# A change to a kernel

A Trainium2 kernel in Tile for eight cores. Each change is traced through the code before it is run; then its result is given, and at the end why.

## The inputs

From the reference program:

~~~python
D_MODEL = 1024
BATCH = 1
SEQ = 2048
DEPTH = 2
HEAD_DIM = 64
ATTN_WIDTH = D_MODEL
N_Q_HEADS = ATTN_WIDTH // HEAD_DIM
N_KV_HEADS = N_Q_HEADS // 4
Q_PER_KV = N_Q_HEADS // N_KV_HEADS
KV_WIDTH = N_KV_HEADS * HEAD_DIM
WINDOW = 128
ATTN_BLOCK = 128
D_INNER = D_MODEL
SSM_HEAD_DIM = 64
N_SSM_HEADS = D_INNER // SSM_HEAD_DIM
N_SSM_GROUPS = 2
SSM_HEADS_PER_GROUP = N_SSM_HEADS // N_SSM_GROUPS
D_STATE = 128
CONV_WIDTH = 4
CHUNK = 128
CONV_CH = D_INNER + 2 * N_SSM_GROUPS * D_STATE
MIX_WIDTH = ATTN_WIDTH + D_INNER
IN_SPLITS = tuple(int(s) for s in np.cumsum([ATTN_WIDTH, KV_WIDTH, KV_WIDTH, ATTN_WIDTH, D_INNER, CONV_CH]))
IN_WIDTH = IN_SPLITS[-1] + N_SSM_HEADS
DEEPNORM_ALPHA = (2.0 * DEPTH) ** 0.25
DEEPNORM_BETA = (8.0 * DEPTH) ** -0.25
LN_EPS = 1e-5
RMS_EPS = 1e-5
kernel_name = "hybrid_swa_sink_ssd_deepnorm"
_drawn_inputs = setup_float32
def setup_float32(seed: int = 0) -> dict:
    key = jax.random.key(0)
    ks = jax.random.split(key, 12)
    f32 = jnp.float32
    x = jax.random.normal(ks[0], (BATCH, SEQ, D_MODEL), f32)
    w_in = jax.random.normal(ks[1], (DEPTH, D_MODEL, IN_WIDTH), f32) * D_MODEL ** -0.5
    conv_w = jax.random.normal(ks[2], (DEPTH, CONV_WIDTH, CONV_CH), f32) * CONV_WIDTH ** -0.5
    conv_b = jax.random.normal(ks[3], (DEPTH, CONV_CH), f32) * 0.02
    dt0 = jnp.exp(jax.random.uniform(ks[4], (DEPTH, N_SSM_HEADS), f32) * (jnp.log(0.1) - jnp.log(0.001)) + jnp.log(0.001))
    dt_bias = dt0 + jnp.log(-jnp.expm1(-dt0))
    a_log = jnp.log(jax.random.uniform(ks[5], (DEPTH, N_SSM_HEADS), f32, 1.0, 16.0))
    d_skip = 1.0 + 0.1 * jax.random.normal(ks[6], (DEPTH, N_SSM_HEADS), f32)
    ssm_norm_w = 1.0 + 0.02 * jax.random.normal(ks[7], (DEPTH, D_INNER), f32)
    sinks = jax.random.normal(ks[8], (DEPTH, N_Q_HEADS), f32)
    w_out = jax.random.normal(ks[9], (DEPTH, MIX_WIDTH, D_MODEL), f32) * (MIX_WIDTH ** -0.5 * DEEPNORM_BETA)
    ln_g = 1.0 + 0.02 * jax.random.normal(ks[10], (DEPTH, D_MODEL), f32)
    ln_b = 0.02 * jax.random.normal(ks[11], (DEPTH, D_MODEL), f32)
    return {"x": x, "w_in": w_in, "conv_w": conv_w, "conv_b": conv_b, "dt_bias": dt_bias,
            "a_log": a_log, "d_skip": d_skip, "ssm_norm_w": ssm_norm_w, "sinks": sinks,
            "w_out": w_out, "ln_g": ln_g, "ln_b": ln_b}
def setup_float32(seed=0):
    import zlib
    import numpy as np
    out = dict(_drawn_inputs(seed))
    spreads = {}
    factors = {'conv_b': 5.864, 'ssm_norm_w': 8.0, 'sinks': 67.087}
    for name, (base, spread) in spreads.items():
        noise = np.random.default_rng([zlib.crc32(name.encode()), seed]).standard_normal(out[name].shape)
        drawn = base * np.exp(spread * noise) if base else spread * noise
        out[name] = __import__('jax').numpy.asarray(drawn.astype(out[name].dtype))
    for name, factor in factors.items():
        out[name] = (out[name] * factor).astype(out[name].dtype)
    return out
def setup_inputs():
    return {k: jnp.asarray(v).astype(jnp.bfloat16) for k, v in setup_float32(0).items()}
~~~

## The kernel

This version passes the check below. Parts that the changes do not touch are left out, as marked.

~~~python
import numpy as np
import ml_dtypes
import concourse.bass as bass
import concourse.tile as tile
from concourse import mybir
F32 = mybir.dt.float32
BF16 = mybir.dt.bfloat16
U8 = mybir.dt.uint8
ALU = mybir.AluOpType
ACTF = mybir.ActivationFunctionType
AX = mybir.AxisListType
GROUPS = [list(range(8))]
ALPHA = (2.0 * 2) ** 0.25
NBUF = 8
MANUAL = {mybir.EngineType.PE}
def input_shard_spec():
    return {}
def _constants():
    p = np.arange(128)
    bf = ml_dtypes.bfloat16
# ... lines 21 to 30 left out
    core = np.zeros((8, 128, 8), np.float32)
    for k in range(8):
        core[k, :, 0] = 0.0 if k == 0 else 1.0
        core[k, :, 4] = 1.0e30 if k == 0 else 0.0
        for t in range(3):
            if k > 0:
                core[k, 3 * (k - 1) + t, 1 + t] = 1.0
    return {"cbf": cbf, "cf": cf, "core": core}
def kernel(tc, ins, outs):
    nc = tc.nc
    V, S, G, T, SY = nc.vector, nc.scalar, nc.gpsimd, nc.tensor, nc.sync
    cons = {k: nc.inline_tensor(v, name="c_" + k) for k, v in _constants().items()}
    x, w_in, w_out = ins["x"], ins["w_in"], ins["w_out"]
    out = outs[0]
    from contextlib import ExitStack
    with ExitStack() as st:
        cp = st.enter_context(tc.sbuf_pool(name="const", bufs=1))
        wp = st.enter_context(tc.sbuf_pool(name="wts", bufs=NBUF))
        lp = st.enter_context(tc.sbuf_pool(name="layer", bufs=1))
        sp = st.enter_context(tc.sbuf_pool(name="work", bufs=2))
        pmm = st.enter_context(tc.psum_pool(name="pmm", bufs=4))
        psS = st.enter_context(tc.psum_pool(name="psS", bufs=1))
        ptp = st.enter_context(tc.psum_pool(name="ptp", bufs=2))
        pid_s = SY.partition_id()
        pid_g = G.partition_id()
        def mm_tile():
            return pmm.tile([128, 512], F32, name="mm", tag="mm")
        def tp_tile():
            return ptp.tile([128, 1024], BF16, name="tp", tag="tp")
        xtok = [lp.tile([128, 1024], BF16, name=f"xtok{b}", tag=f"xtok{b}") for b in range(2)]
        for b in range(2):
            SY.dma_start(out=xtok[b][:], in_=x[0, bass.ds(pid_s * 256 + 128 * b, 128), :])
        cbf = cp.tile([128, 512], BF16, name="cbf")
        S.dma_start(out=cbf[:], in_=cons["cbf"][:, :])
        cf = cp.tile([128, 512], F32, name="cf")
        S.dma_start(out=cf[:], in_=cons["cf"][:, :])
        dist = cf[:, 0:128]
# ... lines 68 to 76 stand in the diff
            i = wnext[0]
            if i >= len(WCH):
                return
            wnext[0] += 1
            l, c0 = WCH[i]
            if c0 >= 0:
                t = wp.tile([128, 8, 512], BF16, name="w", tag="w")
                src = w_in[l, :, c0:c0 + 512].rearrange("(k p) c -> p k c", p=128)
                n = 8 // parts
                for q in range(parts):
                    SY.dma_start(out=t[:, q * n:(q + 1) * n, :], in_=src[:, q * n:(q + 1) * n, :])
            else:
                r0 = (-1 - c0) * 512
                t = wp.tile([128, 4, 1024], BF16, name="w", tag="w")
# ... lines 91 to 109 stand in the diff
            V.tensor_scalar(t[:], t[:], 0.5, None, ALU.mult)
            return t
        brow = load_brow(0)
        for _ in range(NBUF - 2):
            load_next()
# ... lines 115 to 124 stand in the diff
                for k in range(4):
                    G.affine_select(out=d[:, k * 12 + t0:k * 12 + t1, :],
                                    in_=cwb[:, l * 48 + k * 12 + t0:l * 48 + k * 12 + t1].unsqueeze(2)
                                    .to_broadcast([128, t1 - t0, 128]),
# ... lines 129 to 144 stand in the diff
            prev = lp.tile([128, 8, 128], BF16, name="prev", tag="prev")
            outs_ = [kvall, stin, prev]
            if l == 0:
                outs_.append(lp.tile([24, 1024], BF16, name="halo_n", tag="halo1"))
            cm = tc.collective(replica_groups=GROUPS, shared_outs=[t[:] for t in outs_], sems=len(outs_))
            return cm, cm.__enter__(), outs_
        def exchange(cc, i, dst, src, **how):
            inc = cc.remote_dma_broadcast_einops(dst[:], src, remote_sem=cc.sems[i], **how)
            cc.wait_inc(cc.sems[i], inc, acquire=[dst[:]])
        def v_project(l, xT, vsb, b):
            wkv = wtile[(l, 1024)]
            ps = mm_tile()
            for k in range(8):
                T.matmul(ps[:, 0:256], lhsT=xT[:, k, 4 + 128 * b:132 + 128 * b],
                         rhs=wkv[:, k, 256:512], start=k == 0, stop=k == 7)
            S.copy(vsb[:, b, :], ps[:, 0:256])
        def k_project(l, xT, kT, kTs):
            wkv = wtile[(l, 1024)]
            for kp in range(2):
                ps = mm_tile()
                for k in range(8):
                    T.matmul(ps[:, :256], lhsT=wkv[:, k, kp * 128:(kp + 1) * 128], rhs=xT[:, k, 4:260],
                             start=k == 0, stop=k == 7)
                V.tensor_copy(kT[:, kp, :], ps[:, :256])
                S.copy(kTs[64:128, kp, :], ps[0:64, :256])
                S.copy(kTs[0:64, kp, :], ps[64:128, :256])
        def zs_project(l, xT, gzs, b, n):
            wz = wtile[(l, 2560 + 512 * n)]
            ps = mm_tile()
            for k in range(8):
                T.matmul(ps[:], lhsT=xT[:, k, 4 + 128 * b:132 + 128 * b], rhs=wz[:, k, :],
                         start=k == 0, stop=k == 7)
# ... lines 177 to 213 stand in the diff
                t = lp.tile([128, 1024], BF16, name=tag, tag=tag)
                G.dma_start(out=t[:], in_=ins[nm][l].partition_broadcast(128))
                return t
            def bch(ap):
                return ap.unsqueeze(2).to_broadcast([128, 16, 64])
            def bc8(ap):
                return ap.unsqueeze(2).to_broadcast([128, 8, 64])
            def bc2(ap):
                return ap.unsqueeze(1).to_broadcast([128, 2, 16])
            kT = lp.tile([128, 2, 256], BF16, name="kT", tag="kT")
            kTs = lp.tile([128, 2, 256], BF16, name="kTs", tag="kTs")
            vsb = lp.tile([128, 2, 256], BF16, name="vsb", tag="vsb")
            gzs = lp.tile([128, 2, 1024], BF16, name="gzs", tag="gzs")
            if l == 0:
                v_project(l, xT, vsb, 0)
            else:
                v_project(l, xT, vsb, 0)
                zs_project(l, xT, gzs, 0, 0)
                zs_project(l, xT, gzs, 0, 1)
                ln_T_prev(1)
# ... lines 234 to 239 stand in the diff
            hm = lp.tile([128, 768], BF16, name="hm", tag="hm")
            G.tensor_copy(hm[:, 512:768], vsb[:, 1, :])
            G.tensor_copy(hm[:, 0:256].rearrange("p (a t) -> p a t", a=2), kT[:, :, 128:256])
            G.tensor_copy(hm[:, 256:512].rearrange("p (a t) -> p a t", a=2), kTs[:, :, 128:256])
            exchange(cc, 0, kvall, hm[:], repeat="R p f -> S p R f")
            if l == 1:
                diag = build_diag(1)
                brow = load_brow(1)
            wnb, lng, lnb = bcd("ssm_norm_w", "wnb"), bcd("ln_g", "lng"), bcd("ln_b", "lnb")
            diagD = lp.tile([128, 8, 128], BF16, name="diagD", tag="diagD")
            G.affine_select(out=diagD[:], in_=dcol[:, l, :].unsqueeze(2).to_broadcast([128, 8, 128]),
                            compare_op=ALU.is_equal, fill=0.0, base=0, pattern=[[0, 8], [-1, 128]],
                            channel_multiplier=1)
            wdt = wdt2[:, l]
            pd = mm_tile()
            for b in range(2):
                for k in range(8):
                    T.matmul(pd[:, b * 16:b * 16 + 16], lhsT=xT[:, k, 4 + 128 * b:132 + 128 * b], rhs=wdt[:, k, :],
                             start=k == 0, stop=k == 7)
            u = sp.tile([128, 2, 16], F32, name="u", bufs=1)
            V.tensor_tensor(u[:], pd[:, 0:32].rearrange("p (b h) -> p b h", b=2), bc2(bf[:, 0, l, :]), ALU.add)
            e1 = sp.tile([128, 2, 16], F32, name="e1", bufs=1)
            V.scalar_tensor_tensor(e1[:], u[:], -1.0, u[:], ALU.mult, ALU.min)
            S.activation(e1[:], e1[:], ACTF.Exp)
            S.activation(e1[:], e1[:], ACTF.Ln, bias=1.0)
            dt = lp.tile([128, 2, 16], F32, name="dt", tag="dt")
            V.scalar_tensor_tensor(dt[:], u[:], 0.0, e1[:], ALU.max, ALU.add)
            dA = lp.tile([128, 2, 16], F32, name="dA", tag="dA")
            V.tensor_tensor(dA[:], dt[:], bc2(ae[:, l, :]), ALU.mult)
            dAb = lp.tile([128, 2, 16], BF16, name="dAb", tag="dAb")
            V.tensor_copy(dAb[:], dA[:])
            ex = lp.tile([128, 3, 2, 16], F32, name="ex", tag="ex")
            ecs, dte, cdec = ex[:, 0], ex[:, 1], ex[:, 2]
            dd0 = lp.tile([128, 16], F32, name="dd0", tag="dd0")
            def cumsums():
                pc = mm_tile()
                for i in range(3):
                    T.matmul(pc[:, i * 32:(i + 1) * 32], lhsT=cf[:, 128 + i * 128:256 + i * 128],
                             rhs=dA[:].rearrange("p b h -> p (b h)"), start=True, stop=True)
                S.activation(ex[:].rearrange("p a b h -> p (a b h)"), pc[:, 0:96], ACTF.Exp)
                V.tensor_tensor(dd0[:], dte[:, 0, :], cdec[:, 1, :], ALU.mult)
# ... lines 281 to 287 stand in the diff
                else:
                    fb = sp.tile([128, 8], F32, name="fb", bufs=1)
                    V.tensor_scalar(fb[:], lnc[:, 8:16], flag, None, ALU.mult)
                    for k in range(8):
                        V.tensor_scalar(xT[:, k, 1:4], ph[:, k * 3:(k + 1) * 3], lnc[:, k:k + 1],
                                        fb[:, k:k + 1], ALU.mult, ALU.add)
            xsT = lp.tile([128, 8, 256], BF16, name="xsT", tag="xsT")
            bcT = lp.tile([128, 4, 256], BF16, name="bcT", tag="bcT")
            xrs = {}
            def xproj(c):
                wx = wtile[(l, 3584 + 512 * (c // 4))]
                ps = mm_tile()
                o = (c % 4) * 128
                for k in range(8):
                    T.matmul(ps[:, :259], lhsT=wx[:, k, o:o + 128], rhs=xT[:, k, 1:260],
                             start=k == 0, stop=k == 7)
                xr = sp.tile([128, 260], BF16, name="xr", bufs=3)
                S.copy(xr[:, 0:259], ps[:, :259])
                xrs[c] = xr
                if c % 4 == 3:
                    load_next()
            def xconv(c):
                xr = xrs.pop(c)
                pcv = mm_tile()
                T.matmul(pcv[:, :256], lhsT=brow[:, c * 128:(c + 1) * 128], rhs=ones[:], start=True, stop=False)
                for t in range(4):
                    T.matmul(pcv[:, :256], lhsT=diag[:, t * 12 + c, :], rhs=xr[:, t:t + 256],
                             start=False, stop=t == 3)
                th = sp.tile([128, 256], BF16, name="th", bufs=3)
                S.activation(th[:], pcv[:, :256], ACTF.Tanh)
                dst = xsT[:, c, :] if c < 8 else bcT[:, c - 8, :]
                V.scalar_tensor_tensor(dst, th[:], 1.0, pcv[:, :256], ALU.add, ALU.mult)
            qTs = [lp.tile([128, 4, 256], BF16, name=f"qT{kp}", tag=f"qT{kp}") for kp in range(2)]
            def q_tile(kp, g):
                wq = wtile[(l, 512 * kp)]
                ps = mm_tile()
                for k in range(8):
                    T.matmul(ps[:, :256], lhsT=wq[:, k, g * 128:(g + 1) * 128],
                             rhs=xT[:, k, 4:260], start=k == 0, stop=k == 7)
                S.activation(qTs[kp][:, g, :], ps[:, :256], ACTF.Copy, scale=-0.125)
                if g == 3:
                    load_next()
# ... lines 330 to 333 left out
            def att_a(kp, b, gp):
# ... lines 335 to 364 left out
                for s in range(2):
                    V.copy_predicated(Ss[s][:, :, 0:128], mask_u8, Ss[s][:, :, 128:256])
                    for gi in range(2):
# ... lines 368 to 372 left out
                        S.activation(P[:, i, :], pe[:, i, :], ACTF.Exp, bias=mx[:, j:j + 1], scale=-1.0,
                                     accum_out=sm[:, j:j + 1])
                acc[kp, b, gp] = P
            def att_b(kp, b, gp):
                P = acc.pop((kp, b, gp))
                tp = tp_tile()
                for i in range(4):
                    T.transpose(tp[:, i * 128:(i + 1) * 128], P[:, i, :], ident)
                tv = tp[:, 0:512].rearrange("p (i t) -> p i t", i=4)
                po = sp.tile([128, 4, 128], BF16, name="po")
                pp = sp.tile([128, 4, 128], BF16, name="pp")
                V.tensor_tensor(po[:], tv, le_b.unsqueeze(1).to_broadcast([128, 4, 128]), ALU.mult)
                V.tensor_tensor(pp[:], tv, gt_b.unsqueeze(1).to_broadcast([128, 4, 128]), ALU.mult)
                acc[kp, b, gp, 1] = (po, pp)
            an = {}
            def att_c(kp, b, gp):
                kv = 2 * kp + gp
                po, pp = acc.pop((kp, b, gp, 1))
                if gp == 0:
                    acc[kp, b, "av"] = mm_tile()
                av = acc[kp, b, "av"]
                vprev = (vsb[:, 0, kv * 64:(kv + 1) * 64] if b == 1
                         else kvh[:, 512 + kv * 64:512 + (kv + 1) * 64])
                for s in range(2):
                    for gi in range(2):
                        i, j = 2 * s + gi, 4 * gp + 2 * gi + s
                        o = av[:, j * 64:(j + 1) * 64]
                        T.matmul(o, lhsT=po[:, i, :], rhs=vsb[:, b, kv * 64:(kv + 1) * 64],
                                 start=True, stop=False)
                        T.matmul(o, lhsT=pp[:, i, :], rhs=vprev, start=False, stop=True)
                if gp == 1:
                    mx, sm = acc[kp, b]
                    es = sp.tile([128, 8], F32, name="es")
                    V.tensor_tensor(es[:], bf[:, 3, l, 8 * kp:8 * kp + 8], mx[:], ALU.add)
                    S.activation(es[:], es[:], ACTF.Exp)
# ... lines 408 to 414 stand in the diff
            gzt = {}
            def za_tile(kp, g):
                wz = wtile[(l, 1536 + 512 * kp)]
                if g == 0:
                    gzt[kp] = lp.tile([128, 4, 256], BF16, name=f"gz{kp}", tag=f"gz{kp}")
                ps = mm_tile()
                for k in range(8):
                    T.matmul(ps[:, :256], lhsT=wz[:, k, g * 128:(g + 1) * 128],
                             rhs=xT[:, k, 4:260], start=k == 0, stop=k == 7)
                th = sp.tile([128, 256], BF16, name="th", bufs=3)
                S.activation(th[:], ps[:, :256], ACTF.Tanh, scale=0.5)
                V.scalar_tensor_tensor(gzt[kp][:, g, :], th[:], 1.0, ps[:, :256], ALU.add, ALU.mult)
                if g == 3:
                    load_next()
            def gate(kp, b):
                tp = tp_tile()
                for g in range(4):
                    T.transpose(tp[:, g * 128:(g + 1) * 128],
                                an[kp, b][:, 2 * g:2 * g + 2, :].rearrange("p h d -> p (h d)"), ident)
                V.tensor_tensor(attT[kp][:, :, b * 128:(b + 1) * 128], tp[:, 0:512].rearrange("p (g t) -> p g t", g=4),
                                gzt[kp][:, :, b * 128:(b + 1) * 128], ALU.mult)
            xdt, btok = {}, {}
            def b_tok(c):
                tb = tp_tile()
                for g in range(2):
                    T.transpose(tb[:, g * 128:(g + 1) * 128], bcT[:, g, c * 128:(c + 1) * 128], ident)
                bt = sp.tile([128, 256], BF16, name="btok")
                S.copy(bt[:], tb[:, 0:256])
                btok[c] = bt
            def x_tok(c):
                tp = tp_tile()
                for k in range(8):
                    T.transpose(tp[:, k * 128:(k + 1) * 128], xsT[:, k, c * 128:(c + 1) * 128], ident)
                a = lp.tile([128, 16, 64], BF16, name=f"xdt{c}", tag=f"xdt{c}")
# ... lines 449 to 491 left out
            def decay_q(c, q4):
                hs = slice(q4 * 4, q4 * 4 + 4)
                R = sp.tile([128, 4, 128], BF16, name="R", tag="R", bufs=2)
                G.affine_select(out=R[:], in_=dAb[:, c, hs].unsqueeze(2).to_broadcast([128, 4, 128]),
                                compare_op=ALU.is_ge, fill=0.0, base=0, pattern=[[0, 4], [1, 128]],
                                channel_multiplier=-1)
                ps = mm_tile()
                T.matmul(ps[:], lhsT=gt_b, rhs=R[:].rearrange("p h t -> p (h t)"), start=True, stop=True)
                lx = sp.tile([128, 4, 128], BF16, name="lx", tag="b1", bufs=4)
                S.activation(lx[:].rearrange("p h t -> p (h t)"), ps[:], ACTF.Exp)
                V.tensor_tensor(mid[:, 16 * c + q4 * 4:16 * c + q4 * 4 + 4, :], lx[:],
                                cbms[c][:, q4 // 2, :].unsqueeze(1).to_broadcast([128, 4, 128]), ALU.mult)
# ... lines 504 to 517 left out
            def y_off(c, g):
# ... lines 519 to 523 left out
                t1 = sp.tile([128, 8, 64], BF16, name="t1", tag="b1", bufs=4)
                V.tensor_tensor(t1[:], po_[:].rearrange("p (h d) -> p h d", h=8), bc8(ecs[:, c, hs]), ALU.mult)
                t1s[c, g] = t1
            def y_all(c, g):
                if g == 0:
                    gts[c] = sp.tile([128, 2, 512], BF16, name="gt", tag="b2", bufs=3)
                    sss[c] = sp.tile([128, 2], F32, name="ss")
                gt, ss = gts[c], sss[c]
                py = mm_tile()
                for k in range(4):
                    T.matmul(py[:, k * 128:(k + 1) * 128], lhsT=xsT[:, 4 * g + k, c * 128:(c + 1) * 128],
                             rhs=diagD[:, 4 * g + k, :], start=k == 0, stop=False)
                for h in range(8):
                    T.matmul(py[:, h * 64:(h + 1) * 64], lhsT=mid[:, 16 * c + g * 8 + h, :],
                             rhs=xdt[c][:, g * 8 + h, :], start=False, stop=False)
                T.matmul(py[:], lhsT=ident, rhs=t1s[c, g][:].rearrange("p h d -> p (h d)"), start=False, stop=True)
                V.tensor_tensor(gt[:, g, :], py[:], gzs[:, c, g * 512:(g + 1) * 512], ALU.mult)
                sq = sp.tile([128, 512], BF16, name="sq", tag="b1", bufs=4)
                S.activation(sq[:], gt[:, g, :], ACTF.Square, accum_out=ss[:, g:g + 1])
            gns = {}
            def y_norm(c):
                gt, ss = gts[c], sss[c]
                V.tensor_scalar(ss[:], ss[:], 1.0 / 512, 4.0e-5, ALU.mult, ALU.add)
                rs = sp.tile([128, 2], F32, name="rs")
                G.tensor_tensor(rs[:], ss[:], neghalf[:], ALU.pow)
                gn = sp.tile([128, 1024], BF16, name="gn", tag="b2", bufs=3)
                for g in range(2):
                    V.scalar_tensor_tensor(gn[:, g * 512:(g + 1) * 512], gt[:, g, :], rs[:, g:g + 1],
                                           wnb[:, g * 512:(g + 1) * 512], ALU.mult, ALU.mult)
                gns[c] = gn
            def y_T(c):
                tp = tp_tile()
                for k in range(8):
# ... lines 557 to 574 stand in the diff
                    V.scalar_tensor_tensor(r[:, n * 512:(n + 1) * 512], xtok[b][:, n * 512:(n + 1) * 512],
                                           float(ALPHA), ps[:], ALU.mult, ALU.add)
                    V.bn_stats(bst[:, n, :], r[:, n * 512:(n + 1) * 512])
            def ln_stats(b):
                r, bst = rr[b]
                mv = sp.tile([128, 2], F32, name="mv")
                V.bn_aggr(mv[:], bst[:].rearrange("p a b -> p (a b)"))
                rstd = sp.tile([128, 1], F32, name="rstd")
                V.tensor_scalar(rstd[:], mv[:, 1:2], 1.0e-5, None, ALU.add)
                G.tensor_tensor(rstd[:], rstd[:], neghalf[:, 0:1], ALU.pow)
                return r, mv, rstd
            nrms = {}
            def ln_mid(b):
                r, mv, rstd = ln_stats(b)
                nrm = sp.tile([128, 1024], BF16, name="nrm", tag="nrm")
                V.tensor_scalar(nrm[:], r[:], mv[:, 0:1], rstd[:], ALU.subtract, ALU.mult)
                nrms[b] = nrm
                if b == 1:
                    exchange(cc, 3, ex_outs[3], nrm[125:128, :], repeat="R p f -> S (R p) f")
            def ln_T(b):
                nrm = nrms[b]
                tp = tp_tile()
                for k in range(8):
                    T.transpose(tp[:, k * 128:(k + 1) * 128], nrm[:, k * 128:(k + 1) * 128], ident)
                for k in range(8):
                    dst = xT_n[:, k, 4 + 128 * b:132 + 128 * b]
                    src = tp[:, k * 128:(k + 1) * 128]
                    if k % 2:
                        S.activation(dst, src, ACTF.Identity, bias=lnc[:, 8 + k:9 + k], scale=lnc[:, k:k + 1])
                    else:
                        V.tensor_scalar(dst, src, lnc[:, k:k + 1], lnc[:, 8 + k:9 + k], ALU.mult, ALU.add)
            def ln_last(b):
                r, mv, rstd = ln_stats(b)
                obf = lp.tile([128, 1024], BF16, name=f"ob{b}", tag=f"xdt{b}")
                for n in range(2):
                    cs = slice(n * 512, (n + 1) * 512)
                    ob = obf[:, cs]
                    V.tensor_scalar(ob, r[:, cs], mv[:, 0:1], rstd[:], ALU.subtract, ALU.mult)
                    V.tensor_tensor(ob, ob, lng[:, cs], ALU.mult)
                    V.tensor_tensor(ob, ob, lnb[:, cs], ALU.add)
                    exchange(fcc, 2 * b + n, fins[2 * b + n], ob, repeat="R p f -> S p R f")
                    ov = out[0].rearrange("(r b p) d -> b p r d", r=8, b=2)[b]
# ... lines 617 to 733 stand in the diff
            if last:
                cm.__exit__(None, None, None)
                fins = [wp.tile([128, 8, 512], BF16, name="fin", tag="w") for _ in range(3)]
                fd = lp.tile([128, 48, 128], BF16, name="fin3", tag="diag")
                fins.append(fd[:, 0:32, :].rearrange("p a t -> p (a t)").rearrange("p (r t) -> p r t", r=8))
# ... lines 739 to 758 stand in the diff
            for _ in range(4):
                load_next()
            if not last:
                xtok_n = [None, None]
                for b in range(2):
                    xtok_n[b] = lp.tile([128, 1024], BF16, name=f"xtok{b}", tag=f"xtok{b}")
                    G.tensor_tensor(xtok_n[b][:], nrms[b][:], lng[:], ALU.mult)
                    G.tensor_tensor(xtok_n[b][:], xtok_n[b][:], lnb[:], ALU.add)
                ln_T_prev = ln_T
                xT, xtok, halo24 = xT_n, xtok_n, ex_outs[3]
~~~

## The check

Each version is built for the chip and then run in the instruction-level simulator with its race detector on. The run must end, and the outputs must be finite and agree with the reference within bounds. A version can fail by a data race, a semaphore race, a deadlock, NaN or inf, wrong values, a read of memory that it has not written, or a refusal by the build. The simulator fills memory that was never written with NaN and refuses most reads of bytes that still belong to an earlier tile. Tile gives a tile its slot at its first write; tiles of one tag take their slots in the order in which the code first writes them, while other ready work may be reordered; a deadlock over slots is found when the kernel is built.

## Change 1, to the kernel above

~~~diff
--- before.py
+++ after.py
@@ -68,9 +68,10 @@
         ident, le_b, gt_b = cbf[:, 0:128], cbf[:, 128:256], cbf[:, 256:384]
         mask_u8 = cbf[:, 384:512].bitcast(U8).rearrange("p (a t) -> p a t", a=2)
         WCH = []
+        orders = ((1024, 0, 512, 4608, 3584, 4096, 2560, 3072, 1536, 2048),
+                  (1024, 2560, 3072, 0, 512, 4608, 3584, 4096, 1536, 2048))
         for l in range(2):
-            WCH += [(l, c) for c in (1024, 2560, 3072, 0, 4608, 3584, 4096, 512, 1536, 2048)]
-            WCH += [(l, -1 - r) for r in range(4)]
+            WCH += [(l, c) for c in orders[l]] + [(l, -1 - r) for r in range(4)]
         wtile = {}
         wnext = [0]
         def load_next(parts=1):
@@ -91,19 +92,18 @@
                 SY.dma_start(out=t[:], in_=w_out[l, r0:r0 + 512, :].rearrange("(c p) m -> p c m", p=128))
             wtile[(l, c0)] = t
         load_next(4)
+        halo24 = lp.tile([3, 1024], BF16, name="halo3", tag="halo0")
+        SY.dma_start(out=halo24[:], in_=x[0, bass.ds((pid_s * 256 + 2045) % 2048, 3), :])
         core = cp.tile([128, 8], F32, name="core")
         SY.dma_start(out=core[:], in_=cons["core"][bass.ds(pid_s, 1), :, :].rearrange("o p t -> (o p) t"))
         load_next(2)
-        wdt2 = cp.tile([128, 2, 8, 16], BF16, name="wdt2")
-        halo24 = lp.tile([24, 1024], BF16, name="halo24", tag="halo0")
-        for r in range(8):
-            S.dma_start(out=halo24[3 * r:3 * r + 3, :], in_=x[0, r * 256 + 253:r * 256 + 256, :])
         vrA = cp.tile([120, 128], BF16, name="vrA")
         G.dma_start(out=vrA[0:96, :], in_=ins["conv_w"].rearrange("l k (c p) -> (l k c) p", p=128))
+        wdt2 = cp.tile([128, 2, 8, 16], BF16, name="wdt2")
+        G.dma_start(out=wdt2[:, 0], in_=w_in[0, :, 5120:5136].rearrange("(k p) c -> p k c", p=128))
         b4 = cp.tile([128, 4, 32], BF16, name="b4")
         for i, nm in enumerate(("dt_bias", "a_log", "d_skip", "sinks")):
             G.dma_start(out=b4[:, i, :], in_=ins[nm].rearrange("l h -> (l h)").partition_broadcast(128))
-        S.dma_start(out=wdt2[:, 0], in_=w_in[0, :, 5120:5136].rearrange("(k p) c -> p k c", p=128))
         def load_brow(l):
             t = lp.tile([1, 1536], BF16, name="brow", tag="brow")
             G.dma_start(out=t[:], in_=ins["conv_b"][l].rearrange("(o c) -> o c", o=1))
@@ -115,10 +115,6 @@
         vrB = cp.tile([16, 128], BF16, name="vrB")
         G.dma_start(out=vrB[0:8, :], in_=ins["ln_g"][0].rearrange("(c p) -> c p", p=128))
         G.dma_start(out=vrB[8:16, :], in_=ins["ln_b"][0].rearrange("(c p) -> c p", p=128))
-        tp = tp_tile()
-        T.transpose(tp[:, :96], vrA[0:96, :], ident[:96, :96])
-        cwb = cp.tile([128, 96], BF16, name="cwb")
-        V.tensor_scalar(cwb[:], tp[:, :96], 0.5, None, ALU.mult)
         def build_diag(l):
             d = lp.tile([128, 48, 128], BF16, name="diag", tag="diag")
             for t0, t1 in ((8, 12), (0, 8)):
@@ -129,16 +125,6 @@
                                     compare_op=ALU.is_equal, fill=0.0, base=0, pattern=[[0, t1 - t0], [-1, 128]],
                                     channel_multiplier=1)
             return d
-        xT = lp.tile([128, 8, 260], BF16, name="xT", tag="xT")
-        for b in range(2):
-            tp = tp_tile()
-            for k in range(8):
-                T.transpose(tp[:, k * 128:(k + 1) * 128], xtok[b][:, k * 128:(k + 1) * 128], ident)
-            tv = tp[:].rearrange("p (k t) -> p k t", k=8)
-            if b == 0:
-                V.tensor_copy(xT[:, :, 4:132], tv)
-            else:
-                S.copy(xT[:, :, 132:260], tv)
         def open_exchange(l):
             kvall = lp.tile([128, 8, 768], BF16, name="kvall", tag="kvall")
             stin = lp.tile([128, 8, 132], BF16, name="stin", tag="stin")
@@ -177,37 +163,22 @@
             th = sp.tile([128, 512], BF16, name="th5", tag="b1", bufs=4)
             S.activation(th[:], ps[:], ACTF.Tanh, scale=0.5)
             V.scalar_tensor_tensor(gzs[:, b, n * 512:(n + 1) * 512], th[:], 1.0, ps[:], ALU.add, ALU.mult)
+        region = st.enter_context(tc.manual_schedule(engines=MANUAL))
         ones = cp.tile([1, 256], BF16, name="ones")
         V.memset(ones[:], 1.0)
-        bigrow = cp.tile([1, 256], BF16, name="bigrow")
-        V.tensor_scalar(bigrow[:], ones[:], core[0:1, 4:5], None, ALU.mult)
-        sel = cp.tile([24, 3], BF16, name="sel")
-        V.tensor_copy(sel[:], core[0:24, 1:4])
-        flag = core[:, 0:1]
-        bf = cp.tile([128, 4, 2, 16], F32, name="bf")
-        V.tensor_copy(bf[:].rearrange("p a l h -> p (a l h)"), b4[:].rearrange("p a h -> p (a h)"))
-        ae = cp.tile([128, 2, 16], F32, name="ae")
-        S.activation(ae[:], bf[:, 1], ACTF.Exp)
-        V.tensor_scalar(ae[:], ae[:], -1.0, None, ALU.mult)
-        nsink = cp.tile([128, 2, 16], F32, name="nsink")
-        V.tensor_scalar(nsink[:], bf[:, 3], -1.0, None, ALU.mult)
-        dcol = cp.tile([128, 2, 8], F32, name="dcol")
-        for a in range(2):
-            V.tensor_copy(dcol[64 * a:64 * a + 64], bf[64 * a:64 * a + 64, 2].rearrange(
-                "p l (k a) -> p l k a", a=2)[:, :, :, a])
-        neghalf = cp.tile([128, 2], F32, name="neghalf")
-        V.memset(neghalf[:], -0.5)
-        tp = tp_tile()
-        T.transpose(tp[:, :16], vrB[:], ident[:16, :16])
-        lnc = cp.tile([128, 16], F32, name="lnc")
-        V.tensor_copy(lnc[:], tp[:, :16])
-        alibi = cp.tile([128, 16, 128], F32, name="alibi")
-        for h in range(16):
-            V.tensor_scalar(alibi[:, h, :], dist, float(2.0 ** (-8.0 * (h + 1) / 16)), None, ALU.mult)
-        S.dma_start(out=wdt2[:, 1], in_=w_in[1, :, 5120:5136].rearrange("(k p) c -> p k c", p=128))
+        warm = cp.tile([1, 8], F32, name="warm")
+        S.activation(warm[:], ones[:, 0:8], ACTF.Exp)
+        xT = lp.tile([128, 8, 260], BF16, name="xT", tag="xT")
+        for b in range(2):
+            tp = tp_tile()
+            for k in range(8):
+                T.transpose(tp[:, k * 128:(k + 1) * 128], xtok[b][:, k * 128:(k + 1) * 128], ident)
+            tv = tp[:].rearrange("p (k t) -> p k t", k=8)
+            if b == 0:
+                V.tensor_copy(xT[:, :, 4:132], tv)
+            else:
+                S.copy(xT[:, :, 132:260], tv)
         cm, cc, ex_outs = open_exchange(0)
-        diag = build_diag(0)
-        region = st.enter_context(tc.manual_schedule(engines=MANUAL))
         for l in range(2):
             last = l == 1
             def bcd(nm, tag):
@@ -234,6 +205,40 @@
             k_project(l, xT, kT, kTs)
             v_project(l, xT, vsb, 1)
             load_next()
+            if l == 0:
+                tp = tp_tile()
+                T.transpose(tp[:, :96], vrA[0:96, :], ident[:96, :96])
+                cwb = cp.tile([128, 96], BF16, name="cwb")
+                V.tensor_scalar(cwb[:], tp[:, :96], 0.5, None, ALU.mult)
+                diag = build_diag(0)
+                bigrow = cp.tile([1, 256], BF16, name="bigrow")
+                V.tensor_scalar(bigrow[:], ones[:], core[0:1, 4:5], None, ALU.mult)
+                sel = cp.tile([24, 3], BF16, name="sel")
+                V.tensor_copy(sel[:], core[0:24, 1:4])
+                flag = core[:, 0:1]
+                sel3 = cp.tile([3, 3], BF16, name="sel3")
+                V.tensor_scalar(sel3[:], ident[0:3, 0:3], core[0:3, 0:1], None, ALU.mult)
+                bf = cp.tile([128, 4, 2, 16], F32, name="bf")
+                V.tensor_copy(bf[:].rearrange("p a l h -> p (a l h)"), b4[:].rearrange("p a h -> p (a h)"))
+                ae = cp.tile([128, 2, 16], F32, name="ae")
+                S.activation(ae[:], bf[:, 1], ACTF.Exp)
+                V.tensor_scalar(ae[:], ae[:], -1.0, None, ALU.mult)
+                nsink = cp.tile([128, 2, 16], F32, name="nsink")
+                V.tensor_scalar(nsink[:], bf[:, 3], -1.0, None, ALU.mult)
+                dcol = cp.tile([128, 2, 8], F32, name="dcol")
+                for a in range(2):
+                    V.tensor_copy(dcol[64 * a:64 * a + 64], bf[64 * a:64 * a + 64, 2].rearrange(
+                        "p l (k a) -> p l k a", a=2)[:, :, :, a])
+                neghalf = cp.tile([128, 2], F32, name="neghalf")
+                V.memset(neghalf[:], -0.5)
+                alibi = cp.tile([128, 16, 128], F32, name="alibi")
+                for h in range(16):
+                    V.tensor_scalar(alibi[:, h, :], dist, float(2.0 ** (-8.0 * (h + 1) / 16)), None, ALU.mult)
+                G.dma_start(out=wdt2[:, 1], in_=w_in[1, :, 5120:5136].rearrange("(k p) c -> p k c", p=128))
+                tp = tp_tile()
+                T.transpose(tp[:, :16], vrB[:], ident[:16, :16])
+                lnc = cp.tile([128, 16], F32, name="lnc")
+                V.tensor_copy(lnc[:], tp[:, :16])
             if l == 1:
                 cm, cc, ex_outs = open_exchange(l)
             kvall, stin, prev = ex_outs[:3]
@@ -281,7 +286,7 @@
             def halo_cols():
                 ph = mm_tile()
                 for k in range(8):
-                    T.matmul(ph[:, k * 3:(k + 1) * 3], lhsT=halo24[:, k * 128:(k + 1) * 128], rhs=sel[:],
+                    T.matmul(ph[:, k * 3:(k + 1) * 3], lhsT=halo24[:, k * 128:(k + 1) * 128], rhs=sel[:] if l > 0 else sel3[:],
                              start=True, stop=True)
                 if l == 0:
                     V.tensor_copy(xT[:, :, 1:4], ph[:, 0:24].rearrange("p (k t) -> p k t", k=8))
@@ -408,7 +413,7 @@
                     den = sp.tile([128, 8], F32, name="den")
                     V.tensor_tensor(den[:], sm[:], es[:], ALU.add)
                     V.reciprocal(den[:], den[:])
-                    a_ = sp.tile([128, 8, 64], BF16, name="an", bufs=3)
+                    a_ = sp.tile([128, 8, 64], BF16, name="an", bufs=4)
                     V.scalar_tensor_tensor(a_[:], av[:].rearrange("p (h d) -> p h d", h=8), 0.5,
                                            den[:].unsqueeze(2).to_broadcast([128, 8, 64]), ALU.mult, ALU.mult)
                     an[kp, b] = a_
@@ -557,18 +562,18 @@
                     T.transpose(tp[:, k * 128:(k + 1) * 128], gns[c][:, k * 128:(k + 1) * 128], ident)
                 S.copy(ssmT[:, :, c * 128:(c + 1) * 128], tp[:].rearrange("p (k t) -> p k t", k=8))
             ops, rr = {}, {}
-            def out_half(b, n, half):
-                if half == 0:
+            def out_part(b, n, i0, i1):
+                if i0 == 0:
                     ops[b, n] = (psS.tile([128, 512], F32, name=f"S{n}", tag=f"S{n}") if b == 0 else mm_tile())
                 ps = ops[b, n]
-                for i in range(8 * half, 8 * half + 8):
+                for i in range(i0, i1):
                     if i < 8:
                         lh = attT[i // 4][:, i % 4, b * 128:(b + 1) * 128]
                     else:
                         lh = ssmT[:, i - 8, b * 128:(b + 1) * 128]
                     T.matmul(ps[:], lhsT=lh, rhs=wtile[(l, -1 - i // 4)][:, i % 4, n * 512:(n + 1) * 512],
                              start=i == 0, stop=i == 15)
-                if half == 1:
+                if i1 == 16:
                     if n == 0:
                         rr[b] = (sp.tile([128, 1024], F32, name="r", tag="f4"), sp.tile([128, 2, 6], F32, name="bst"))
                     r, bst = rr[b]
@@ -617,117 +622,102 @@
                     SY.dma_start(out=ov[:, :, cs], in_=fins[2 * b + n][:])
             for g in range(4):
                 q_tile(0, g)
-            cumsums()
             att_a(0, 1, 0)
             halo_cols()
-            xproj(8)
-            xproj(9)
-            xconv(8)
+            q_tile(1, 0)
+            q_tile(1, 1)
             att_b(0, 1, 0)
             att_a(0, 1, 1)
-            xproj(10)
-            xconv(9)
-            att_c(0, 1, 0)
+            q_tile(1, 2)
+            q_tile(1, 3)
+            cumsums()
             halo_kv()
-            xproj(11)
-            xconv(10)
-            att_b(0, 1, 1)
-            xproj(0)
-            xconv(11)
-            att_a(0, 0, 0)
-            att_c(0, 1, 1)
-            xproj(1)
-            xconv(0)
-            b_tok(0)
-            xproj(2)
-            xconv(1)
-            att_b(0, 0, 0)
-            att_a(0, 0, 1)
-            xproj(3)
-            xconv(2)
-            att_c(0, 0, 0)
-            b_tok(1)
-            xproj(4)
-            xconv(3)
-            att_b(0, 0, 1)
-            xproj(5)
-            xconv(4)
-            att_c(0, 0, 1)
-            xproj(6)
-            xconv(5)
-            xproj(7)
-            xconv(6)
-            q_tile(1, 0)
-            xconv(7)
-            q_tile(1, 1)
+            groups = [(0, 1, 0), (0, 1, 1), (1, 1, 0), (1, 1, 1), (0, 0, 0), (0, 0, 1), (1, 0, 0), (1, 0, 1)]
+            tiles = [8, 9, 10, 11, 0, 1, 2, 3, 4, 5, 6, 7]
+            seq = []
+            for i, c in enumerate(tiles):
+                seq.append((xproj, c))
+                if i > 0:
+                    seq.append((xconv, tiles[i - 1]))
+            seq.append((xconv, tiles[-1]))
+            att_c(*groups[0])
+            att_b(*groups[1])
+            pos = 0
+            for i in range(2, 9):
+                if i < 8:
+                    att_a(*groups[i])
+                take = 4 if i in (2, 5) else 3
+                part = seq[pos:pos + take]
+                pos += take
+                part[0][0](part[0][1])
+                part[1][0](part[1][1])
+                att_c(*groups[i - 1])
+                for f, c in part[2:]:
+                    f(c)
+                if i == 5:
+                    b_tok(0)
+                if i == 6:
+                    b_tok(1)
+                if i < 8:
+                    att_b(*groups[i])
+            for f, c in seq[pos:]:
+                f(c)
+            zs_project(l, xT, gzs, 1, 0)
             x_tok(0)
             x_tok(1)
-            q_tile(1, 2)
             xd0 = x_decay(G, 0, dd0[:])
             xd1 = x_decay(V, 1, dte[:, 1, :])
-            q_tile(1, 3)
+            zs_project(l, xT, gzs, 1, 1)
             if l == 0:
                 zs_project(l, xT, gzs, 0, 0)
+            load_next()
             send_states(xd0, xd1)
             mid = lp.tile([128, 48, 128], BF16, name="mid", tag="diag")
             s0 = mid[:, 32:40, :].rearrange("p a t -> p (a t)").rearrange("p (h d) -> p h d", h=16)
             prev1 = mid[:, 40:48, :].rearrange("p a t -> p (a t)").rearrange("p (h d) -> p h d", h=16)
-            att_a(1, 1, 0)
-            zs_project(l, xT, gzs, 1, 0)
+            if l == 0:
+                zs_project(l, xT, gzs, 0, 1)
             load_next()
             decay_cb(0)
-            att_b(1, 1, 0)
-            att_a(1, 1, 1)
-            if l == 0:
-                zs_project(l, xT, gzs, 0, 1)
-            zs_project(l, xT, gzs, 1, 1)
-            load_next()
             decay_cb(1)
-            att_c(1, 1, 0)
+            za_tile(0, 0)
+            decay_q(0, 0)
+            za_tile(0, 1)
+            decay_q(0, 1)
+            za_tile(0, 2)
+            decay_q(0, 2)
             scan()
-            att_b(1, 1, 1)
-            att_a(1, 0, 0)
-            za_tile(0, 0)
-            za_tile(0, 1)
-            decay_q(0, 0)
-            decay_q(0, 1)
-            att_c(1, 1, 1)
-            att_b(1, 0, 0)
-            att_a(1, 0, 1)
-            za_tile(0, 2)
             za_tile(0, 3)
-            decay_q(0, 2)
             decay_q(0, 3)
-            att_c(1, 0, 0)
             late = lp.tile([128, 16, 256], BF16, name="late", tag="kvall")
             attT = [late[:, 0:4], late[:, 4:8]]
             ssmT = late[:, 8:16]
+            za_tile(1, 0)
+            gate(0, 0)
+            decay_q(1, 0)
+            za_tile(1, 1)
+            gate(0, 1)
+            decay_q(1, 1)
             own_state()
-            att_b(1, 0, 1)
-            za_tile(1, 0)
-            za_tile(1, 1)
-            gate(0, 0)
-            att_c(1, 0, 1)
-            decay_q(1, 0)
-            decay_q(1, 1)
-            gate(0, 1)
             za_tile(1, 2)
+            decay_q(1, 2)
             za_tile(1, 3)
+            decay_q(1, 3)
+            out_part(0, 0, 0, 4)
+            gate(1, 0)
+            out_part(0, 1, 0, 4)
+            gate(1, 1)
             prev_state()
             y_off(0, 0)
             y_off(0, 1)
-            gate(1, 0)
-            decay_q(1, 2)
-            decay_q(1, 3)
-            out_half(0, 0, 0)
+            out_part(0, 0, 4, 8)
             y_all(0, 0)
-            gate(1, 1)
             y_all(0, 1)
-            out_half(0, 1, 0)
+            out_part(0, 1, 4, 8)
             y_off(1, 0)
             y_off(1, 1)
             y_norm(0)
-            out_half(1, 0, 0)
+            out_part(1, 0, 0, 8)
             y_all(1, 0)
             y_T(0)
             y_all(1, 1)
@@ -739,20 +729,20 @@
                 cm = tc.collective(replica_groups=GROUPS, shared_outs=[t[:] for t in fins], sems=4)
                 fcc = cm.__enter__()
             y_norm(1)
-            out_half(0, 0, 1)
-            out_half(0, 1, 1)
-            y_T(1)
-            out_half(1, 1, 0)
+            out_part(0, 0, 8, 16)
+            out_part(0, 1, 8, 16)
             if last:
                 ln_last(0)
-                out_half(1, 0, 1)
-                out_half(1, 1, 1)
-                ln_last(1)
             else:
                 xT_n = lp.tile([128, 8, 260], BF16, name="xT_n", tag="xT")
                 ln_mid(0)
-                out_half(1, 0, 1)
-                out_half(1, 1, 1)
+            y_T(1)
+            out_part(1, 1, 0, 8)
+            out_part(1, 0, 8, 16)
+            out_part(1, 1, 8, 16)
+            if last:
+                ln_last(1)
+            else:
                 ln_T(0)
                 ln_mid(1)
             cm.__exit__(None, None, None)
~~~

### Trace

1. Hunks in diff order.
 - `orders` gives each layer its own chunk order; pool `wts`, tag `w`, 8 slots.
 - `halo24` for layer 0 becomes `[3, 1024]`, loaded through `bass.ds((pid_s * 256 + 2045) % 2048, 3)`; the first `wdt2` load moves to the G queue.
 - The `vrA` transpose, `cwb`, the `xT` build, the constants and `build_diag(0)` move into the manual PE region; most sit in an `if l == 0:` block after `v_project(l, xT, vsb, 1)`. `warm` and `sel3` are new.
 - `halo_cols` picks `sel3` for layer 0.
 - Tag `an` goes from 3 to 4 buffers.
 - `out_half` becomes `out_part(b, n, i0, i1)`; banks S0, S1 and tag `mm`.
 - The main sequence is reordered: q tiles, attention groups, xproj/xconv, zs, za, decay, gates, out parts.
 - `ln_last(0)` and `ln_mid(0)` move ahead of `y_T(1)`.

2. Halo rows. Core 3 gives 768+2045 = 2813, mod 2048 = 765, so rows 765..767, which are the three before its first row 768. Core 0 gives 2045..2047, in bounds. Core 1 gives 253. Could core 0 leak the sequence's end? `core[k, :, 0] = 0.0 if k == 0` on all partitions, and `sel3 = ident[0:3, 0:3] * core[0:3, 0:1]`, so core 0 multiplies by a zero matrix, while the others multiply by the identity. The matmul has K=3, M=128, N=3; column t holds row 253+t and goes to `xT[:, :, 1:4]`. Layer 1 still has a `[24, 1024]` tile with `sel`, which is `[24, 3]`. Values agree. What remains is whether a static range estimate of `% 2048` (0..2047, plus 3) would be refused; no printed line shows such a check, and the real maximum ends at 2048.

3. Names and first reads. `sel3`, `flag`, `bf`, `ae`, `dcol`, `nsink`, `alibi`, `bigrow` and `lnc` are written at l=0 before `diagD` reads `dcol`, before `u` reads `bf`, and before `att_a`. `cwb` is assigned before `build_diag(0)` is called; `build_diag(1)` finds the same kept tile. `ones` is memset before `warm` and `bigrow`. `warm` is a ScalarE Exp from SBUF to SBUF that nothing reads. `wdt2[:, 0]` and `[:, 1]` are disjoint halves, each loaded before its `pd` matmul. `diag` is read first in `xconv`, later than its build.

4. Could moving these into the manual region form a cycle? PE runs xT transposes, v, k, v, then the `vrA` transpose, whose input is a DMA on G issued earlier. G builds diag after `cwb`, then the `hm` copies and the exchange. PE's first wait on a peer is `halo_kv`, after all of that. No edge runs back from G's wait into a later PE instruction.

5. Weight slots, layer 0. Prefilled: 1024, 0, 512, 4608, 3584, 4096, 2560, 3072. Then:
 - after `v_project(1)`: load 9 (1536) replaces 1024, done.
 - `q_tile(0,3)`: 10 (2048) replaces 0. `q_tile(1,3)`: 11 (-1) replaces 512.
 - `xproj(11)`, `(3)`, `(7)`: 12, 13, 14 replace 4608, 3584, 4096, each just finished.
 - after `zs(1,1)` and `zs(0,0)`: 15 replaces 2560, last read by `zs(0,0)`. After `zs(0,1)`: 16 replaces 3072.
 - `za_tile(0,3)`, `(1,3)`: 17, 18. The final four: 19..22.
 22 = 14+8, so layer 1 starts with 1024, 2560, 3072, 0, 512, 4608, 3584, 4096.

6. Layer 1: load 24 (2048) at `q_tile(0,3)`; could it need 2560's slot, still wanted by `zs(1,0)`? Chunk 0's slot is free then. Even if 2560 were chosen, PE needs nothing later than load 22 until `za_tile`, and `zs(1,0)` precedes it. Loads 23..28 exhaust the list; later calls return. The three `fin` tiles plus four w_out chunks make 7 of 8.

7. Sequence by hand. `seq` has 1+22+1 = 24 entries; takes are 4,3,3,4,3,3,3 = 23, leaving `xconv(7)` for the last loop. At i=5 entries 0..13 are done, which include `xconv(8)`, `(9)`, `(11)`, so `b_tok(0)` reads written `bcT`. `x_tok` follows all convolutions. At most two `xr` live of 3.

8. Attention. `att_c(i-1)` runs before `att_b(i)`, so one po/pp pair is live. kp=1 first appears at group 2, after all `q_tile(1,*)`. b=0 starts at group 4, after `halo_kv`. The allocation of `mx`, `sm` is in left-out lines; the order overlaps two (kp, b) pairs: group 4 begins when (0,1) has ended in `att_c` of group 1, and only (1,1) is open.

9. PSUM tag `mm`, 4 banks. The worst span is `av` of group 4, opened at i=5: two part entries, two more at i=6, then `att_c(5)`. That is four tiles after `av`. Would the fourth be forced onto `av`'s bank? Slots come from a free pool, and each xproj bank is freed by its `S.copy`, each xconv bank by its `scalar_tensor_tensor`. Neither waits for `att_c(5)`. This span closes.

10. `an` opens (0,1), (1,1), (0,0), (1,0) before `gate(0,0)`: four live at once, and `bufs=4` holds them. The change supplies the fourth.

11. Gates and out parts. `gate(0,*)` follows `za_tile(0,3)`; `gate(1,*)` follows `za_tile(1,3)`. `out_part(0,0,0,4)` reads `attT[0]`, b=0, after `gate(0,0)`; `(0,n,4,8)` reads `attT[1]` after `gate(1,0)`; `(1,0,0,8)` after both b=1 gates. Parts 8..16 for b=0 follow `y_T(0)`, for b=1 `y_T(1)`. Start falls only on i=0, stop on i=15, and each group owns its bank, so a `start` elsewhere clears no bits here: the Trainium skill's PSUM page limits the zero region to one bank. S0 and S1 are now held from before `prev_state`; its body is left out, so whether it takes S0 is not settled, but the printed users are `ops` and apparently the scores.

12. Tail. `late` takes kvall's slot after `halo_kv`. `mid` takes diag's slot after `xconv(7)`, since its first writes come later. `xT_n` is first written in `ln_T(0)`, past every read of `xT`. `ln_last(0)` writes tag `xdt0`, whose last reads are `y_all(0,*)`, and sends through `fcc`, already opened. Exchange order 0 to 3 is unchanged on all cores.

13. Weighing. Most buffer counts, slots, indices and producers close on printed lines. Among those left open are the modulo offset's treatment at build and the S0/S1 hold across `prev_state`. The riskiest new access is the halo load, closed by the exact row arithmetic and the zero flag on core 0. The forecast is a pass.

Verdict before the run: it passes the check (chance of passing: 80 in 100).

### Result

The version passed the check.

## Why change 1 passed

A near version read memory that it had not written, or went out of bounds:

~~~text
concourse.bass_interp.WorkerFailure: Worker process crashed during simulation: 1 (exit code 1), 2 (exit code 1), 3 (exit code 1), 4 (exit code 1), 5 (exit code 1), 6 (exit code 1), 8 (exit code 1)
Worker 1 raised ValueError: halo24_137: access pattern [[3072, 8], [1, 3072]] at element offset 0, with 2-byte elements, spans bytes [0, 6144) of each partition, counted from the tensor's first byte there, but the tensor's bytes there are [0, 2048). On trn2 a run past the end does not wrap into the next partition: it lands on whatever is allocated after the tensor in the same one. Keep the access inside the tensor, or allocate one tensor that covers the whole range
[cut]
~~~

From that version to this one:

~~~diff
--- before.py
+++ after.py
@@ -93,10 +93,9 @@
             wtile[(l, c0)] = t
         load_next(4)
+        halo24 = lp.tile([3, 1024], BF16, name="halo3", tag="halo0")
+        SY.dma_start(out=halo24[:], in_=x[0, bass.ds((pid_s * 256 + 2045) % 2048, 3), :])
         core = cp.tile([128, 8], F32, name="core")
         SY.dma_start(out=core[:], in_=cons["core"][bass.ds(pid_s, 1), :, :].rearrange("o p t -> (o p) t"))
         load_next(2)
-        halo24 = lp.tile([24, 1024], BF16, name="halo24", tag="halo0")
-        S.dma_start(out=halo24[:].rearrange("(r t) d -> r t d", r=8),
-                    in_=x[0].rearrange("(r t) d -> r t d", r=8)[:, 253:256, :])
         vrA = cp.tile([120, 128], BF16, name="vrA")
         G.dma_start(out=vrA[0:96, :], in_=ins["conv_w"].rearrange("l k (c p) -> (l k c) p", p=128))
@@ -218,4 +217,6 @@
                 V.tensor_copy(sel[:], core[0:24, 1:4])
                 flag = core[:, 0:1]
+                sel3 = cp.tile([3, 3], BF16, name="sel3")
+                V.tensor_scalar(sel3[:], ident[0:3, 0:3], core[0:3, 0:1], None, ALU.mult)
                 bf = cp.tile([128, 4, 2, 16], F32, name="bf")
                 V.tensor_copy(bf[:].rearrange("p a l h -> p (a l h)"), b4[:].rearrange("p a h -> p (a h)"))
@@ -286,5 +287,5 @@
                 ph = mm_tile()
                 for k in range(8):
-                    T.matmul(ph[:, k * 3:(k + 1) * 3], lhsT=halo24[:, k * 128:(k + 1) * 128], rhs=sel[:],
+                    T.matmul(ph[:, k * 3:(k + 1) * 3], lhsT=halo24[:, k * 128:(k + 1) * 128], rhs=sel[:] if l > 0 else sel3[:],
                              start=True, stop=True)
                 if l == 0:
~~~

The new halo load is where this change could most easily have broken. `halo24 = lp.tile([3, 1024], BF16, name="halo3", tag="halo0")` is filled by one DMA whose destination is the plain tile: dim 0 is three partitions, one row apart, 1024 elements each. Rows start at `(pid_s * 256 + 2045) % 2048`: 2045 on core 0, 253 on core 1, 765 on core 3. `sel3` is a 3 by 3 identity scaled by `core[0:3, 0:1]`, hence zero on core 0, so the sequence's tail does not leak there.

The near version wrote `halo24[:].rearrange("(r t) d -> r t d", r=8)` as the destination. Its three-row step went into dim 0 and the remaining rows into the free dimension: `[[3072, 8], [1, 3072]]`. That is 3072 × 2 = 6144 bytes per partition where the tile has 1024 × 2 = 2048, and the simulator refused it. The rule is in the message and on the Trainium skill's DMA page: only dim 0 reaches partitions, and later steps run along the same one. That page says such a DMA builds and mis-addresses on trn2; no chip run was made.

The kernel before the change was protected by eight separate DMAs into `halo24[3 * r:3 * r + 3, :]`. The other tight spot is `av` with four banks of tag `mm`; xproj and xconv release theirs without `att_c`.

The trace in hindsight. The forecast was right. Step 2 decided it: the row arithmetic, the K=3 matmul and the zero flag all recount. It did not test the destination's partition layout, which is where the near version fell; the plain `halo24[:]` closes that. Recounted too: 24 entries in `seq` against takes of 23, 22 loads before layer 1, and four live `an` tiles.

Step 8 left `mx` and `sm` to unprinted lines. Steps 11 and 13 left S0/S1 across `prev_state`, and step 12 assumed kvall's last reader. Step 9 rests on slots coming from a free pool, step 2 on the `% 2048` offset being accepted. The pass settles these for the build and the simulator only.

To carry over. When several small DMAs into an SBUF tile are merged into one, check that only dim 0 of the SBUF-side pattern steps partitions, and that the bytes per partition stay within the tile's row.
